# A change to a kernel

A Trainium2 kernel in raw Bass. Each change is traced through the code before it is run; then its result is given, and at the end why.

## The inputs

From the reference program:

~~~python
D_MODEL = 1024
BATCH = 1
SEQ = 256
DEPTH = 2
DEC_BATCH = 8
DEC_SEQ = 4
PAST_LEN = 2048
PAGE_SIZE = 128
A_WIDTH = D_MODEL
A_GROUPS = 8
A_GROUP_DIM = A_WIDTH // A_GROUPS
A_CHUNK = 128
R_HEADS = 4
R_QK_DIM = D_MODEL // R_HEADS
R_V_DIM = 2 * R_QK_DIM
R_QK_WIDTH = R_HEADS * R_QK_DIM
R_V_WIDTH = R_HEADS * R_V_DIM
R_CHUNK = 128
ROPE_BASE = 10000.0
IN_COLS = 2 * A_WIDTH + 2 * R_QK_WIDTH + 2 * R_V_WIDTH + 2 * D_MODEL
N_GROUPS = 4
EXPERTS_PER_GROUP = 8
N_EXPERTS = N_GROUPS * EXPERTS_PER_GROUP
TOP_K = 2
EXPERT_DIM = 256
EPS = 1e-6
kernel_name = "hybrid_gmlp_retention_hmoe_decode_step"
_drawn_inputs = setup_inputs
def setup_inputs(seed: int = 0) -> dict:
    key = jax.random.key(seed)
    ks = jax.random.split(key, 24)
    nrm = jax.random.normal
    D = D_MODEL
    f32 = jnp.float32
    return {
        "x_prompt": nrm(ks[0], (BATCH, SEQ, D), f32),
        "x_sample": nrm(ks[1], (DEC_BATCH, DEC_SEQ, D), f32),
        "state_ret": 0.05 * nrm(ks[2], (DEPTH, DEC_BATCH, R_HEADS, R_QK_DIM, R_V_DIM), f32),
        "c_prompt": nrm(ks[3], (BATCH, D), f32),
        "c_sample": nrm(ks[4], (DEC_BATCH, D), f32),
        "w_mod": 0.5 * D ** -0.5 * nrm(ks[5], (DEPTH, D, 6 * D), f32),
        "b_mod": 0.02 * nrm(ks[6], (DEPTH, 6 * D), f32),
        "norm1_g": 1.0 + 0.02 * nrm(ks[7], (DEPTH, D), f32),
        "w_in": D ** -0.5 * nrm(ks[8], (DEPTH, D, IN_COLS), f32),
        "ln_v_g": 1.0 + 0.02 * nrm(ks[9], (DEPTH, A_WIDTH), f32),
        "ln_v_b": 0.02 * nrm(ks[10], (DEPTH, A_WIDTH), f32),
        "w_s": A_CHUNK ** -0.5 * nrm(ks[11], (DEPTH, A_GROUPS, A_CHUNK, A_CHUNK), f32),
        "b_s": 1.0 + 0.02 * nrm(ks[12], (DEPTH, A_GROUPS, A_CHUNK), f32),
        "w_a_out": A_WIDTH ** -0.5 * nrm(ks[13], (DEPTH, A_WIDTH, D), f32),
        "w_b_out": R_V_WIDTH ** -0.5 * nrm(ks[14], (DEPTH, R_V_WIDTH, D), f32),
        "w_o": D ** -0.5 * nrm(ks[15], (DEPTH, D, D), f32),
        "norm2_g": 1.0 + 0.02 * nrm(ks[16], (DEPTH, D), f32),
        "w_router_group": D ** -0.5 * nrm(ks[17], (DEPTH, D, N_GROUPS), f32),
        "b_router_group": 0.01 * nrm(ks[18], (DEPTH, N_GROUPS), f32),
        "w_router_expert": D ** -0.5 * nrm(ks[19], (DEPTH, D, N_EXPERTS), f32),
        "b_router_expert": 0.01 * nrm(ks[20], (DEPTH, N_EXPERTS), f32),
        "w_gate": D ** -0.5 * nrm(ks[21], (DEPTH, N_EXPERTS, D, EXPERT_DIM), f32),
        "w_up": D ** -0.5 * nrm(ks[22], (DEPTH, N_EXPERTS, D, EXPERT_DIM), f32),
        "w_down": EXPERT_DIM ** -0.5 * nrm(ks[23], (DEPTH, N_EXPERTS, EXPERT_DIM, D), f32),
        "final_g": 1.0 + 0.02 * nrm(jax.random.fold_in(key, 99), (D,), f32),
    }
def setup_inputs(seed=0):
    import zlib
    import numpy as np
    out = dict(_drawn_inputs(seed))
    spreads = {}
    factors = {'ln_v_g': 2.761,
     'ln_v_b': 2.86,
     'b_s': 7.474,
     'norm2_g': 3.329,
     'b_router_group': 8.0,
     'b_router_expert': 6.963,
     'final_g': 2.856}
    for name, (base, spread) in spreads.items():
        noise = np.random.default_rng([zlib.crc32(name.encode()), seed]).standard_normal(out[name].shape)
        drawn = base * np.exp(spread * noise) if base else spread * noise
        out[name] = __import__('jax').numpy.asarray(drawn.astype(out[name].dtype))
    for name, factor in factors.items():
        out[name] = (out[name] * factor).astype(out[name].dtype)
    return out
~~~

## The kernel

This version passes the check below. Parts that the changes do not touch are left out, as marked.

~~~python
import math
from contextlib import ExitStack
import numpy as np
import concourse.bass as bass
from concourse import mybir
D = 1024
SEQ = 256
DEPTH = 2
NB, NT = 8, 4
NS = NB * NT
TOK = SEQ + NS
PAST = 2048
P = 128
KT = D // P
HEADS, DK, DV = 4, 256, 512
QKW, VW = HEADS * DK, HEADS * DV
GROUPS, PER_GROUP, FE = 4, 8, 256
NE = GROUPS * PER_GROUP
ROWS = 1 + NB
EPS = 1e-6
SLOT = 4096
RING = 4
CAP = 64
OCAP = 128
PACK = 2 * TOK
HEAD = TOK + CAP
TAIL = PACK - HEAD
HGW = PACK + OCAP
PAIRS = NE // 2
NOVER = (2 * TOK) // (CAP + 1)
MODS = 12
# ... lines 32 to 37 left out
TOKEN_SLOTS = len(SLOT_STEPS)
MOE_SLOTS = NE // 2 * 3
LAYER_SLOTS = TOKEN_SLOTS + MOE_SLOTS
AHEAD = 6
def layer_steps(l):
    early = [("mod", (0, i)) for i in range(4)] + [("fold", "start"), ("scale", 1), ("affine", 1)] if l == 0 else [("affine", 1)]
    begin = [("rstd", 1)] + early
    gmlp = (
        [("v", 0), ("v", 1), ("u", 0), ("lnfold", 0), ("u", 1), ("lnfold", 1)]
# ... lines 47 to 60 stand in the diff
        + [("gr", 0), ("st", 0), ("gr", 1), ("st", 1), ("gr", 2), ("st", 2), ("gr", 3), ("st", 3)]
        + [("r1", 0), ("gb", 0), ("st", 4), ("y", 0), ("kt", 1), ("sc", 1), ("st", 5), ("r1", 1), ("y", 1)]
        + [("kt", 2), ("sc", 2), ("st", 6), ("r1", 2), ("y", 2), ("kt", 3), ("sc", 3), ("st", 7), ("r1", 3), ("y", 3)]
# ... lines 64 to 83 stand in the diff
}
FOLD_OF = {m: (l, name, n) for (l, name), group in GROUPS_OF_MODS.items() for n, m in enumerate(group)}
YBANK = 7
def tiles_of(step, l):
    kind, i = step
    if kind in ("v", "vr", "gr"):
        return ["p0", "p1", "s"]
    if kind in ("u", "ga", "a", "q", "k", "gb", "o"):
# ... lines 92 to 98 left out
    if kind == "r1":
        return ["r0", "r1", "y0"]
# ... lines 101 to 112 stand in the diff
    return ["t"]
# ... lines 114 to 118 left out
for _l in range(DEPTH):
    if _l == 0:
        use((0, "ss1"), YBANK)
    for _s in STEPS[_l]:
# ... lines 123 to 126 left out
        for _g in (g for g, group in GROUPS_OF_MODS.items() if _s == ("mod", group[0])):
            use((_g, "modt"), YBANK)
        for _t in tiles_of(_s, _l):
# ... lines 130 to 137 stand in the diff
                use((_l, _s, "modp"), _n)
            use((_l + 1, "ss1"), 2)
# ... lines 140 to 146 left out
        kind, i = _s
# ... lines 148 to 150 left out
        elif _s in SLOT_OF:
# ... lines 152 to 154 left out
    for _p in range(PAIRS):
# ... lines 156 to 171 left out
    l, step = key
# ... lines 173 to 178 left out
CONSTS = {}
# ... lines 180 to 186 stand in the diff
    ("drow", NE), ("dhalf", NE),
# ... lines 188 to 190 left out
CW = _at
CFIRST = P + ROWS + 1
PFIRST = 6 * KT + 2 * KT
PARAMS = {}
# ... lines 195 to 201 left out
PW = _at
def decay(head):
    return math.log1p(-(2.0 ** (-5 - head)))
def constants():
    f = np.float32
    c = np.zeros((P, CW), f)
    def put(name, value):
        at, width = CONSTS[name]
        c[:, at:at + width] = np.asarray(value, f).reshape(P, width)
    p = np.arange(P)
# ... lines 212 to 217 stand in the diff
    inv_freq = np.power(f(10000.0), -np.arange(half, dtype=f) / f(half)).astype(f)
    pos = np.concatenate([np.arange(SEQ), np.tile(PAST + np.arange(NT), NB)]).astype(f)
# ... lines 220 to 224 left out
    scale = DK ** -0.5
# ... lines 226 to 254 left out
SG_AT = VV_AT + 2 * VW + DV
# ... lines 256 to 262 left out
SAMPLES = slice(SEQ, TOK)
TTILES = ((0, P), (1, P), (2, NS))
def build(nc, stream, consts, params, x_in, c_in, gfin, y_out, state_out, state_sample_out, v_out):
    f32, i32 = mybir.dt.float32, mybir.dt.int32
    ALU, ACT, AX = mybir.AluOpType, mybir.ActivationFunctionType, mybir.AxisListType
    with ExitStack() as ctx:
        def sb(name, shape, dt=f32):
            return ctx.enter_context(nc.sbuf_tensor(name, shape, dt))
        def sem(name):
            return ctx.enter_context(nc.semaphore(name))
        ring = [sb(f"ring{r}", [P, SLOT]) for r in range(RING)]
        cst = sb("cst", [P, CW])
        prm = sb("prm", [P, PW])
        xT = sb("xT", [P, KT, TOK])
        hT = sb("hT", [P, KT, TOK])
        cT = sb("cT", [P, KT, 32])
        mods = sb("mods", [P, DEPTH, 6 * KT, ROWS])
        bias_next = sb("bias_next", [P, 6 * KT])
# ... lines 281 to 287 stand in the diff
        stats = sb("stats", [P, 2, 6])
        moments = sb("moments", [P, 4, 2])
        rstd = sb("rstd", [P, 2])
# ... lines 291 to 300 left out
        gfs = sb("gfs", [P, KT])
        ovd = sb("ovd", [P, KT * TOK])
        slotcol = sb("slotcol_now", [P, 1])
        ps = [ctx.enter_context(nc.psum_tensor(f"ps{b}", [P, 512], f32)) for b in range(8)]
        def C(name):
            at, width = CONSTS[name]
            return cst[:, at:at + width]
        def R(name):
            at, width = PARAMS[name]
            return prm[:, at:at + width]
        def cut(ap, *shape):
            if len(shape) == 1:
                return ap
            names = "abc"[:len(shape)]
            return ap.rearrange(f"p ({' '.join(names)}) -> p {' '.join(names)}", **dict(zip(names, shape)))
# ... lines 316 to 334 left out
        place = [0]
        def X(*shape):
            at = place[0]
            place[0] += int(np.prod(shape))
            return W(at, *shape)
        xs = [W(0, KT, P)]
        ovw = work[:, KT * P:KT * P + SLOT]
        psel = X(3, PACK)
        htok = X(3, D)
        place[0] = KT * P + SLOT
        square = {1: W(place[0], KT, TOK), 2: W(SG_AT, KT, TOK)}
        hg = X(KT, HGW)
# ... lines 347 to 359 left out
        g4, g4b, eg, col = X(3, 4), X(3, 4), X(3, 4), X(16, 3)
        oh12, cnt, slots, picked = X(2, 3, NE), X(3, NE), X(3, NE), X(3, NE)
# ... lines 362 to 367 stand in the diff
        acc_ready = [sem(f"acc_ready{b}") for b in range(8)]
# ... lines 369 to 372 left out
        rest_loaded = sem("rest_loaded")
        params_loaded = [sem(f"params_loaded{l}") for l in range(DEPTH)]
        head_next = sem("head_next")
# ... lines 376 to 381 stand in the diff
        samples_ready = sem("samples_ready")
# ... lines 383 to 402 left out
        sel_ready = sem("sel_ready")
# ... lines 404 to 414 left out
        def bank(key):
            return TILES[key][0]
        def wait_reads(eng, keys, free=None):
            least = {}
            for key in keys:
                b, u = TILES[key]
                least[b] = max(least.get(b, 0), u + 1)
            if free is not None:
                b, u = TILES[free]
                least[b] = max(least.get(b, 0), u)
            for b, value in least.items():
                if value > 0:
                    eng.wait_ge(acc_free[b], value)
        def wait_free(pe, key, reads=()):
            wait_reads(pe, reads, free=key)
            return ps[bank(key)]
        def wait_made(eng, key):
            b, u = TILES[key]
            eng.wait_ge(acc_ready[b], u + 1)
            return ps[b]
        def made(ins, key):
            ins.then_inc(acc_ready[bank(key)], 1)
        def taken(ins, key):
            ins.then_inc(acc_free[bank(key)], 1)
        def xs_of(p):
            return first_xs if p == 0 else xs[p % 2]
        def norm_of(l, n):
            return 2 * l + n - 1
        def tiles(l, step, names):
            return [(l, step, name) for name in names]
# ... lines 445 to 450 left out
        def _(sp):
            def load(n):
                sp.dma_start(ring[n % RING][:, :], row(stream, row_of(LOADS[n]))).then_inc(slot_loaded[n % RING], 16)
            sp.dma_start(cT[:, :, :], c_in).then_inc(c_loaded, 16)
            sp.dma_start(xT[:, :, :], x_in).then_inc(x_loaded, 16)
            sp.dma_start(prm[:, 0:PFIRST], params[0, :, 0:PFIRST]).then_inc(head_loaded, 16)
            sp.dma_start(bias_next[:, :], params[1, :, 0:6 * KT]).then_inc(head_loaded, 16)
# ... lines 458 to 467 stand in the diff
                else:
                    wait_made(sp, LAST_TILE[before])
                load(n)
            for half in range(4):
                sp.wait_ge(y_ready, 2 * half + 2)
                sp.dma_start(y_out[:, 2 * half:2 * half + 2, :], hT[:, 2 * half:2 * half + 2, :]).then_inc(y_stored, 16)
            sp.wait_ge(y_stored, 64)
        @block.gpsimd
        def _(pool):
            pool.memset(ones[:, :], 1.0).then_inc(setup_done, 1)
            pool.memset(novf[:, :], 0.0).then_inc(setup_done, 1)
            pool.wait_ge(rest_loaded, 32)
# ... lines 480 to 486 left out
                pool.tensor_tensor(rstd[:, m:m + 1], rstd[:, m:m + 1], C("half"), ALU.pow).then_inc(rstd_ready, 1)
            for l in range(DEPTH):
# ... lines 489 to 499 left out
                for step in STEPS[l]:
# ... lines 501 to 511 left out
                    elif kind == "st":
# ... lines 513 to 516 left out
                        pool.tensor_tensor(kzm[:, i % 2, :], kzs[:, :], C("zetas")[:, i:i + 1].broadcast_to([P, DK]), ALU.mult).then_inc(kzm_ready, 1)
# ... lines 518 to 520 left out
                    elif kind == "y":
                        inverse_root(l, n_var)
                        n_var += 1
                        wait_reads(pool, tiles(l, step, ("f0", "f1")))
                        pool.dma_start(row(state_out, l * HEADS + i), r1[:, i % 2, :, :].rearrange("p d e -> p (d e)")).then_inc(rf_stored, 16)
# ... lines 526 to 531 stand in the diff
                    pool.dma_start(prm[:, 0:PFIRST], params[l + 1, :, 0:PFIRST]).then_inc(head_next, 16)
                first = pool.value_load(novi[0:1, 0:1], min_val=0, max_val=DEPTH * NOVER)
                number = pool.value_load(novi[0:1, 1:2], min_val=0, max_val=NOVER)
                with pool.If(number > 0):
                    wait_made(pool, (l, ("pair", 0), f"g{KT // 2 - 1}"))
                    with pool.Fori(0, number) as n:
                        o = first + n
                        gu = pool.value_load(otab[0:1, 0, bass.ds(n, 1)], min_val=0, max_val=LAYER_SLOTS - 1)
                        dn = pool.value_load(otab[0:1, 1, bass.ds(n, 1)], min_val=0, max_val=LAYER_SLOTS - 1)
                        half = pool.value_load(otab[0:1, 2, bass.ds(n, 1)], min_val=0, max_val=1)
                        halves = stream.rearrange("s p (q w) -> s q p w", q=2)
                        pool.wait_ge(over_gu_made, o + 1)
                        pool.dma_start(ovw, row(stream, l * LAYER_SLOTS + gu)).then_inc(over_gu_loaded, 16)
# ... lines 545 to 552 left out
        def _(pe):
            pending = []
            def mm(out, lhsT, rhs, start, stop, **k):
                return nc.tensor.matmul(out, lhsT, rhs, start=start, stop=stop, **k)
            def transposed(out, in_, ident):
                return mm(out, in_, ident, True, True, is_transpose=True)
            def slot(l, key):
                n = LOAD_AT[l, key]
                pe.wait_ge(slot_loaded[n % RING], 16 * (n // RING + 1))
                return ring[n % RING]
            def ss(m, key, f):
                if f == 0:
                    wait_free(pe, key)
                pe.wait_ge(square_ready, m * KT + f + 1)
                last = mm(ps[bank(key)][:, 0:TOK], ones[:, :], square[2 - (m + 1) % 2][:, f, :], f == 0, f == KT - 1)
                if f == KT - 1:
                    made(last, key)
            def feature_major(l, step, act, k_tiles=KT, cols=4, reads=()):
                w = cut(slot(l, step)[:, :], k_tiles, cols * P)
                for c in range(cols):
                    out = wait_free(pe, (l, step, f"c{c}"), reads if c == 0 else ())
# ... lines 574 to 581 stand in the diff
                for tt in range(2):
# ... lines 583 to 596 left out
            def fold_pending(group=None):
# ... lines 598 to 604 left out
                for c in range(4):
                    at = (4 * n + c) * ROWS
# ... lines 607 to 609 left out
            def mod_product(l, step):
                w = cut(slot(l, step)[:, :], KT, 512)
                out = wait_free(pe, (l, step, "modp"))
                for half in range(2):
                    for j in range(4):
                        last = mm(out[32 * j:32 * j + 32, :], cT[:, 2 * j + half, :], w[:, 2 * j + half, :],
                                  half == 0, half == 1, skip_group_check=True)
# ... lines 617 to 626 stand in the diff
                    out = wait_free(pe, key)
                    made(mm(out[:, 0:TOK], yslot[:, ft * P:ft * P + P], pt[:, p % 2, :], True, True), key)
# ... lines 629 to 631 left out
            for l in range(DEPTH):
                for step in STEPS[l]:
# ... lines 634 to 641 left out
                    elif step == ("rstd", 1):
                        if l == 0:
# ... lines 644 to 650 stand in the diff
                        if l == 0 and step == ("u", 0):
                            pe.wait_ge(rest_loaded, 32)
# ... lines 653 to 756 left out
                    elif kind == "bt":
                        out = wait_free(pe, (l, step, "t"))
                        tt, q = i // 4, i % 4
                        for c in range(4):
                            last = transposed(out[:, c * P:c * P + P], sg[:, tt, q * DV + c * P:q * DV + c * P + P], C("ident"))
                        made(last, (l, step, "t"))
# ... lines 763 to 786 stand in the diff
                        for tt, rows in TTILES:
                            mm(out, ones[0:rows, :], to_tiles(above[0:rows, tt, :], 3), tt == 0, False, skip_group_check=True)
                        mm(out[:, 0, :], C("tri"), cnt[:, 0, :], False, False, skip_group_check=True)
# ... lines 790 to 811 stand in the diff
                    out = wait_free(pe, (l, pair, "gu"))
                    w = [cut(slot(l, ("pair", p, q))[:, :], KT, 512) for q in range(2)]
                    for k in range(KT):
                        for q in range(2):
                            last = mm(out[64 * q:64 * q + 64, :], xs_of(p)[:, k, CAP * q:CAP * q + CAP], w[q][:, k, :],
# ... lines 817 to 828 stand in the diff
                            made(mm(cut(out[:, 0:4 * rows], 4, rows), ones[0:rows, :], diag[0:rows, 4 * tt:4 * tt + 4, 0:rows], True, True), (l, pair, f"bc{tt}"))
# ... lines 830 to 832 left out
                        with pe.If(number > 0):
                            wait_reads(pe, tiles(l, pair, [f"g{n}" for n in range(KT // 2)] + ["bc0", "bc1", "bc2"]))
# ... lines 835 to 861 left out
                        wait_reads(pe, tiles(l, ("pair", p - 1), ("y0", "y1")))
# ... lines 863 to 871 left out
                    for half in range(2):
                        out = wait_free(pe, (l, pair, f"y{half}"), [(l, pair, "t")])
# ... lines 874 to 881 left out
                wait_reads(pe, tiles(l, ("pair", PAIRS - 1), ("y0", "y1")))
                pe.wait_ge(pt_ready, l * PAIRS + PAIRS)
                for ft in range(KT):
# ... lines 885 to 894 stand in the diff
            def apply(out, in_, func, **k):
                return act.activation(out, in_, func, **k)
# ... lines 897 to 900 left out
            def square_of(m, f):
# ... lines 902 to 905 left out
                apply(square[2 - (m + 1) % 2][:, f, :], xT[:, f, :], ACT.Square).then_inc(square_ready, 1)
            def load_sqrt():
                apply(spare[:, :], C("eps"), ACT.Sqrt)
            def root(key):
                out = wait_made(act, key)
                taken(apply(rms, out[:, 0:TOK], ACT.Sqrt, scale=1.0 / D, bias=C("eps")), key)
# ... lines 912 to 917 left out
            def windows(l, p):
                if p == 0:
                    act.wait_ge(offsets_ready, l + 1)
                    wait_reads(act, tiles(l, ("gather", 0), [f"g{k}" for k in range(KT)]))
                if p == 1:
                    wait_reads(act, tiles(l, ("pair", 0), [f"g{k}" for k in range(KT // 2)]))
                    act.wait_ge(tables_ready, l + 1)
                at = [act.value_load(offi[0:1, 2 * p + q:2 * p + q + 1], min_val=0, max_val=PACK) for q in range(2)]
                for q in range(2):
                    last = apply(xs_of(p)[:, :, CAP * q:CAP * q + CAP], hg[:, :, bass.ds(at[q], CAP)], ACT.Copy)
                last.then_inc(xs_ready, 1)
            act.wait_ge(c_loaded, 16)
            apply(cT[:, :, :], cT[:, :, :], ACT.Silu).then_inc(silu_c_ready, 1)
            act.wait_ge(head_loaded, 48)
            load_sqrt()
            for l in range(DEPTH):
                n_var = 3
                for step in STEPS[l]:
# ... lines 936 to 938 left out
                    elif kind == "rstd":
# ... lines 940 to 946 stand in the diff
                        shift = 0 if i == 1 else 3 * KT
                        for k in range(KT):
                            act.wait_ge(scaled_ready, m * KT + k + 1)
                            apply(hT[:, k, 0:SEQ], hT[:, k, 0:SEQ], ACT.Identity, scale=scaled[:, k, 0:1],
                                  bias=mod_of(l)[:, shift + k, 0:1]).then_inc(affine_ready, 1)
# ... lines 952 to 1015 left out
                    elif kind == "o":
                        if i == 0:
# ... lines 1018 to 1029 stand in the diff
                            if n == 0:
                                apply(eg, g4, ACT.Exp).then_inc(exp_out, 1)
                            else:
                                apply(col[:, 8, :], col[:, 7, :], ACT.Exp).then_inc(exp_out, 1)
# ... lines 1034 to 1038 left out
                for p in range(PAIRS):
                    pair = ("pair", p)
# ... lines 1041 to 1049 stand in the diff
                        act.wait_ge(tables_ready, l + 1)
                        first = act.value_load(novi[0:1, 0:1], min_val=0, max_val=DEPTH * NOVER)
                        number = act.value_load(novi[0:1, 1:2], min_val=0, max_val=NOVER)
                        with act.If(number > 0):
                            wait_reads(act, tiles(l, pair, [f"g{k}" for k in range(KT // 2)]))
                            with act.Fori(0, number) as n:
                                o = first + n
                                at = act.value_load(otab[0:1, 3, bass.ds(n, 1)], min_val=0, max_val=PACK)
                                act.wait_ge(over_gu_made, o + 1)
                                apply(xs[0][:, :, :], hg[:, :, bass.ds(at, OCAP)], ACT.Copy).then_inc(over_xs_ready, 1)
                                act.wait_ge(over_gu_made, o + 2)
                                silu_gate(ps[2][:, :], over_hid, 4).then_inc(over_hidden, 1)
                                act.wait_ge(over_hidden, o * TURNS + 4)
# ... lines 1063 to 1083 stand in the diff
                dve.drain()
# ... lines 1085 to 1091 left out
            def layer_norm(rows, n, l, gain, offset):
# ... lines 1093 to 1098 left out
                dve.tensor_tensor(rows, rows, offset, ALU.add).then_inc(ln_ready, 1)
# ... lines 1100 to 1104 left out
            def take_mods(group):
                l, first = GROUPS_OF_MODS[group][0]
                n = 4 * len(GROUPS_OF_MODS[group])
                bias = (R("bmod") if l == 0 else bias_next)[:, 4 * first:4 * first + n].rearrange("p (f o) -> p f o", o=1).broadcast_to([P, n, ROWS])
                out = wait_made(dve, (group, "modt"))
                taken(dve.tensor_tensor(mod_of(l)[:, 4 * first:4 * first + n, :], cut(out[:, 0:n * ROWS], n, ROWS), bias, ALU.add), (group, "modt"))
                settle()
# ... lines 1112 to 1119 stand in the diff
                wait_reads(dve, [key])
                dve.reciprocal(rms, rms)
                settle()
            def samples(l, n, part):
                shift = 0 if n == 1 else 3 * KT
                hs = by_sequence(hT[:, :, :])
                if part == 0:
                    each = rms[:, SAMPLES].rearrange("p (o t) -> p o t", o=1).broadcast_to([P, KT, NS])
# ... lines 1128 to 1132 left out
            def prompt(k):
                dve.tensor_tensor(hT[:, k, 0:SEQ], xT[:, k, 0:SEQ], rms[:, 0:SEQ], ALU.mult).then_inc(scaled_ready, 1)
            def gated_add(out, gate, f, key, n):
# ... lines 1136 to 1138 left out
                settle()
# ... lines 1140 to 1151 stand in the diff
                dve.scalar_tensor_tensor(pt[:, buf, :], rows4[:, 1, :], slotcol[:, :], rows4[:, 3, :], ALU.is_equal, ALU.mult)
# ... lines 1153 to 1160 left out
            def spread(ap, n):
# ... lines 1162 to 1177 left out
            best, gi, gsum, gw, m1, i1, i2 = (col[:, n, :] for n in range(7))
# ... lines 1179 to 1185 stand in the diff
                dve.tensor_tensor(g4, groups, spread(best, GROUPS), ALU.subtract).then_inc(exp_in, 1)
# ... lines 1187 to 1200 left out
                each = e12.rearrange("p c (t o) -> p c t o", o=1).broadcast_to([P, 2, 3, NE])
# ... lines 1202 to 1207 left out
            def places(l):
# ... lines 1209 to 1225 left out
                dve.tensor_copy(nbb[0:NE, :], diff[0:NE, 2:3].broadcast_to([NE, P])).then_inc(counts_ready, 1)
# ... lines 1227 to 1234 left out
                settle()
# ... lines 1236 to 1242 stand in the diff
                key = (l, ("gather", 0), "ob")
# ... lines 1244 to 1300 left out
            for l in range(DEPTH):
                n_var = 3
                for step in STEPS[l]:
# ... lines 1304 to 1310 left out
                    elif kind == "rstd":
# ... lines 1312 to 1317 left out
                        else:
                            invert((l, f"ss{i}"))
                            for k in range(KT):
                                prompt(k)
# ... lines 1322 to 1327 stand in the diff
                                samples(l, i, part_n)
                                settle()
                    elif step == ("v", 1):
                        dve.wait_ge(rest_loaded, 32)
                        dve.wait_ge(params_loaded[l], 16)
# ... lines 1333 to 1389 left out
                            dve.tensor_tensor(y1, x1, C("cos"), ALU.mult)
                            dve.tensor_tensor(y2, x1, C("sin"), ALU.mult)
                            dve.tensor_tensor(rope[:, 0, :], x2, C("sin"), ALU.mult)
                            dve.tensor_tensor(rope[:, 1, :], x2, C("cos"), ALU.mult)
# ... lines 1394 to 1474 left out
                    taken(dve.tensor_tensor(hid[:, :, :], hid[:, :, :], up, ALU.mult), (l, pair, "gu"))
                    if p == 0:
                        wait_reads(dve, tiles(l, pair, ("bc0", "bc1", "bc2")))
# ... lines 1478 to 1510 left out
                    taken(dve.tensor_copy(yslot[:, 512:1024], out[:, :]), (l, pair, "y1"))
# ... lines 1512 to 1523 left out
                settle()
# ... lines 1525 to 1532 stand in the diff
def kernel(**inputs):
# ... lines 1534 to 1543 left out
    starts, at = {}, 0
# ... lines 1545 to 1548 left out
        for (kind, i), n in SLOT_OF.items():
# ... lines 1550 to 1573 left out
    params = np.zeros((DEPTH + 1, P, PW), f)
# ... lines 1575 to 1578 left out
        def put(name, value):
            at, width = PARAMS[name]
            params[ll][:, at:at + width] = value.reshape(P, width)
# ... lines 1582 to 1596 left out
        put("wr", k_tiles(router))
# ... lines 1598 to 1626 left out
~~~

## The check

Each version is built for the chip and then run in the instruction-level simulator with its race detector on. The run must end, and the outputs must be finite and agree with the reference within bounds. A version can fail by a data race, a semaphore race, a deadlock, NaN or inf, wrong values, a read of memory that it has not written, or a refusal by the build. The simulator fills memory that was never written with NaN and refuses most reads of bytes that still belong to an earlier tile.

## Change 1, to the kernel above

~~~diff
--- before.py
+++ after.py
@@ -47,14 +47,12 @@
         + [("mix", i) for i in range(4)] + [("mixs", j) for j in range(4)]
         + [("ga", 0), ("ga", 1), ("a", 0), ("a", 1)]
     )
-    late = [("mod", (l, i)) for i in range(4 if l == 0 else AHEAD, 10)]
+    late = [("mod", (l, i)) for i in (range(4, MODS) if l == 0 else range(AHEAD, 10))]
     columns = [(kind, i) for kind in ("q", "k") for i in range(2)] + [("vr", i) for i in range(4)]
     spread = []
     for n, step in enumerate(columns):
-        spread.append(step)
-        if n < len(late):
-            spread.append(late[n])
-        if n == len(late):
+        spread += [step] + late[n:n + 1]
+        if n == min(len(late), len(columns) - 1):
             spread += [("fold", "token"), ("scale", 2)]
     retention = (
         [("kts", 0), ("scs", 0), ("kt", 0), ("sc", 0)]
@@ -64,20 +62,19 @@
         + [("ysum", 0), ("gb", 1), ("bts", 0)] + [("bt", i) for i in range(8)]
         + [("b", i) for i in range(4)]
     )
-    more = [("mod", (1, i)) for i in range(4)] if l == 0 else []
+    ahead = [("mod", (1, i)) for i in range(4)] if l == 0 else [("mod", (1, 10)), ("mod", (1, 11)), ("busy", 4), ("busy", 3)]
+    group = ("fold", "next" if l == 0 else "gate")
     route = (
-        [("ssq", 2), ("o", 0), ("o", 1), ("mod", (l, 10)), ("rstd", 2), ("affine", 2), ("mod", (l, 11))] + more[0:1]
-        + [("fold", "gate"), ("logits", 0), ("htok", 0)] + more[1:2] + [("place", 0)] + more[2:4]
-        + [("gather", 0), ("offsets", 0)] + [("fold", "next")] * (l == 0)
+        [("ssq", 2), ("o", 0), ("o", 1), ahead[0], ("rstd", 2), ahead[1], ("affine", 2), ("logits", 0), ("htok", 0)]
+        + [ahead[2], ("place", 0), ahead[3], ("gather", 0), ("offsets", 0), group]
     )
     return begin + gmlp + spread + retention + route
 STEPS = [layer_steps(l) for l in range(DEPTH)]
 LAST_MODS = [[("mod", (1, i)) for i in range(4, AHEAD)], []]
 GROUPS_OF_MODS = {
     (0, "start"): [(0, i) for i in range(4)],
-    (0, "token"): [(0, i) for i in range(4, 10)],
+    (0, "token"): [(0, i) for i in range(4, MODS)],
     (1, "token"): [(1, i) for i in range(AHEAD, 10)],
-    (0, "gate"): [(0, 10), (0, 11)],
     (1, "gate"): [(1, 10), (1, 11)],
     (0, "next"): [(1, i) for i in range(4)],
     (0, "last"): [(1, i) for i in range(4, AHEAD)],
@@ -101,12 +98,12 @@
     if kind == "y":
         return ["y1", "f0", "f1"]
     if kind == "htok":
-        return [f"h{j}" for j in range(6)]
+        return ["lgt"] + [f"h{j}" for j in range(5)]
     if kind == "place":
         return ["pos", "cnt"]
     if kind == "gather":
         return [f"g{k}" for k in range(KT // 2)] + ["ob"] + [f"g{k}" for k in range(KT // 2, KT)]
-    if kind in ("ysum", "offsets", "ssq", "scale", "affine", "fold", "rstd"):
+    if kind in ("ysum", "offsets", "ssq", "scale", "affine", "fold", "rstd", "busy"):
         return []
     if kind == "logits":
         return ["lg"]
@@ -130,8 +127,9 @@
             use((_l, _s, _t), turn % 7)
             turn += 1
     for _p in range(PAIRS):
-        late = [(f"g{k}", 5 + k % 3) for k in range(KT // 2)] + [("bc0", 2), ("bc1", 3), ("bc2", 4)] if _p == 0 else []
-        for _t, _b in [("gu", _p % 2)] + late + [("t", 2), ("y0", 3), ("y1", 4)]:
+        early = [(f"g{k}", 4 + k) for k in range(4)] if _p == 0 else []
+        late = [("bc0", 2), ("bc1", 3), ("bc2", 1)] if _p == 0 else []
+        for _t, _b in early + [("gu", _p % 2)] + late + [("t", 2), ("y0", 3), ("y1", 4)]:
             use((_l, ("pair", _p), _t), _b)
         if _p == PAIRS - 1:
             for _n, _s in enumerate(LAST_MODS[_l]):
@@ -180,7 +178,7 @@
 _at = 0
 for _name, _width in [
     ("ident", P), ("modfold", ROWS), ("eps", 1),
-    ("tri", P), ("tri_incl", P), ("fold", P), ("cos", TOK), ("sin", TOK),
+    ("tri", P), ("tri_incl", P), ("tri_copies", P), ("fold", P), ("cos", TOK), ("sin", TOK),
     ("decay", HEADS * P), ("xi", HEADS * P), ("xis", 2 * HEADS * NS), ("masks", P), ("mixmask", NS),
     ("zeta", HEADS), ("zetas", NB), ("iota", PACK), ("iota4", 4), ("iota8", 8), ("iota32", NE),
     ("base32", NE), ("slotcol", 1), ("half", 1), ("novr", NOVER), ("gurow", NE),
@@ -212,6 +210,7 @@
     put("ident", np.eye(P))
     put("modfold", (p[:, None] % NS == np.arange(ROWS)[None, :]))
     put("tri", p[:, None] < p[None, :])
+    put("tri_copies", p[:, None] < p[None, :] % NS)
     put("tri_incl", p[:, None] <= p[None, :])
     put("fold", (p[:, None] % NS == p[None, :] % NS) * 0.25)
     half = DK // 2
@@ -281,7 +280,6 @@
         scaled = sb("scaled", [P, KT, ROWS])
         modp = sb("modp", [P, 2, 512])
         ones = sb("ones", [P, P])
-        brd = sb("brd", [P, 36])
         spare = sb("spare", [P, 1])
         work = sb("work", [P, WORK])
         rope = sb("rope", [P, 2, TOK])
@@ -362,6 +360,7 @@
         oh1, oh2 = oh12[:, 0, :, :], oh12[:, 1, :, :]
         diff, nbb, nn = X(NE), X(P), X(P)
         otf, obe, rowoff, vals, packed = X(4, NOVER), X(3, NE), X(NE), X(3, 4), X(2, 3)
+        lgs = X(3, P)
         assert place[0] <= WORK
         slot_loaded = [sem(f"slot_loaded{r}") for r in range(RING)]
         state_stored = [sem(f"state_stored{r}") for r in range(RING)]
@@ -376,6 +375,7 @@
         setup_done = sem("setup_done")
         silu_c_ready = sem("silu_c_ready")
         square_ready = sem("square_ready")
+        sum_ready = sem("sum_ready")
         scale_ready = sem("scale_ready")
         scaled_ready = sem("scaled_ready")
         affine_ready = sem("affine_ready")
@@ -458,10 +458,11 @@
             sp.dma_start(cst[:, 0:CFIRST], consts[:, 0:CFIRST]).then_inc(head_loaded, 16)
             for n in range(RING):
                 load(n)
-            sp.dma_start(cst[:, CFIRST:CW], consts[:, CFIRST:CW]).then_inc(rest_loaded, 16)
-            sp.dma_start(gfs[:, :], gfin).then_inc(rest_loaded, 16)
-            sp.dma_start(prm[:, PFIRST:PW], params[0, :, PFIRST:PW]).then_inc(params_loaded[0], 16)
             for n in range(RING, len(LOADS)):
+                if n == RING + 1:
+                    sp.dma_start(cst[:, CFIRST:CW], consts[:, CFIRST:CW]).then_inc(rest_loaded, 16)
+                    sp.dma_start(gfs[:, :], gfin).then_inc(rest_loaded, 16)
+                    sp.dma_start(prm[:, PFIRST:PW], params[0, :, PFIRST:PW]).then_inc(params_loaded[0], 16)
                 before = LOADS[n - RING]
                 if before in STATE_TURN:
                     sp.wait_ge(state_stored[n % RING], 16 * STATE_TURN[before])
@@ -526,6 +527,12 @@
                     elif kind == "ysum":
                         inverse_root(l, n_var)
                         n_var += 1
+                    elif kind == "o":
+                        for f in range(max(1, 4 * i), min(4 * i + 4, KT - 1)):
+                            pool.wait_ge(square_ready, norm_of(l, 2) * KT + f + 1)
+                            if f > 1:
+                                pool.drain()
+                            pool.tensor_tensor(square[2][:, 0, :], square[2][:, 0, :], square[2][:, f, :], ALU.add).then_inc(sum_ready, 1)
                 assert n_var == VARS
                 pool.wait_ge(tables_ready, l + 1)
                 if l + 1 < DEPTH:
@@ -574,8 +581,6 @@
                     for k in range(k_tiles):
                         last = mm(out[:, 0:TOK], w[:, k, c * P:c * P + P], act[:, k, :], k == 0, k == k_tiles - 1)
                     made(last, (l, step, f"c{c}"))
-                    if step[0] == "o" and 4 * step[1] + c >= 1:
-                        ss(norm_of(l, 2), (l, "ss2"), 4 * step[1] + c - 1)
             def token_major(l, step):
                 w = cut(slot(l, step)[:, :], KT, 512)
                 m = norm_of(l, 1)
@@ -617,10 +622,17 @@
                 made(last, (l, step, "modp"))
                 fold_pending()
                 pending.append((l, step))
-            def gather(out, k, cols):
-                for tt, rows in TTILES:
-                    last = mm(out, htok[0:rows, tt, k * P:k * P + P], psel[0:rows, tt, cols], tt == 0, tt == 2)
-                return last
+            def gather(keys, four, cols, at):
+                for k in range(4 * four, 4 * four + 4):
+                    out = wait_free(pe, keys[k % 4]) if at == 0 else ps[bank(keys[k % 4])]
+                    for tt in range(2):
+                        mm(out[:, at:at + cols.stop - cols.start], htok[:, tt, k * P:k * P + P], psel[:, tt, cols], tt == 0, False, skip_group_check=True)
+                for k in range(4 * four, 4 * four + 4):
+                    rows = slice(32 * (k % 4), 32 * (k % 4) + 32)
+                    out = ps[bank(keys[k % 4])][:, at:at + cols.stop - cols.start]
+                    last = mm(out, htok[rows, 2, four * P:four * P + P], psel[rows, 2, cols], False, True, skip_group_check=True)
+                    if at + 2 * (cols.stop - cols.start) > 512:
+                        made(last, keys[k % 4])
             def scatter(l, p, fts):
                 for ft in fts:
                     key = (l, ("pair", p), f"c{ft}")
@@ -644,7 +656,11 @@
                             for f in range(KT):
                                 ss(0, (0, "ss1"), f)
                     elif step == ("rstd", 2):
-                        ss(norm_of(l, 2), (l, "ss2"), KT - 1)
+                        out = wait_free(pe, (l, "ss2"))
+                        pe.wait_ge(sum_ready, (l + 1) * (KT - 2))
+                        mm(out[:, 0:TOK], ones[:, :], square[2][:, 0, :], True, False)
+                        pe.wait_ge(square_ready, norm_of(l, 2) * KT + KT)
+                        made(mm(out[:, 0:TOK], ones[:, :], square[2][:, KT - 1, :], False, True), (l, "ss2"))
                     elif kind in ("v", "vr", "gr"):
                         token_major(l, step)
                     elif kind in ("u", "ga", "q", "k", "gb"):
@@ -763,24 +779,33 @@
                     elif kind == "logits":
                         wr = cut(R("wr"), KT, 36)
                         m = norm_of(l, 2)
-                        out = cut(wait_free(pe, (l, step, "lg"))[:, 0:192], 3, 64)
-                        pe.wait_ge(scale_ready, m + 1)
-                        each = brd[0:36, :].rearrange("p (o e) -> p o e", o=1).broadcast_to([36, 3, 36])
-                        mm(out[:, :, 0:36], ones[0:36, :], each, True, False, skip_group_check=True)
+                        out = wait_free(pe, (l, step, "lg"))
                         pe.wait_ge(samples_ready, m + 1)
                         for k in range(KT):
                             pe.wait_ge(affine_ready, m * KT + k + 1)
-                            for tt, rows in TTILES:
-                                last = mm(out[0:rows, tt, 0:36], hT[:, k, tt * P:tt * P + rows], wr[:, k, :], False, k == KT - 1, skip_group_check=True)
+                            last = mm(out[0:36, 0:TOK], wr[:, k, :], hT[:, k, :], k == 0, k == KT - 1)
                         made(last, (l, step, "lg"))
                     elif kind == "htok":
-                        for j in range(6):
-                            tt, half = j // 2, j % 2
-                            rows = TTILES[tt][1]
+                        for j in range(5):
+                            if j == 1:
+                                out = wait_free(pe, (l, step, "lgt"), [(l, ("logits", 0), "lg")])
+                                for tt in range(3):
+                                    last = transposed(out[:, tt * 64:tt * 64 + 36], lgs[0:36, tt, :], C("ident")[0:36, 0:36])
+                                made(last, (l, step, "lgt"))
                             out = wait_free(pe, (l, step, f"h{j}"))
-                            for kk in range(4):
-                                last = transposed(out[0:rows, kk * P:kk * P + P], hT[:, 4 * half + kk, tt * P:tt * P + rows], C("ident"))
+                            if j < 4:
+                                tt, half = j // 2, j % 2
+                                for kk in range(4):
+                                    last = transposed(out[:, kk * P:kk * P + P], hT[:, 4 * half + kk, tt * P:tt * P + P], C("ident"))
+                            else:
+                                for half in range(2):
+                                    for kk in range(4):
+                                        last = mm(out[32 * kk:32 * kk + 32, half * P:half * P + P], hT[:, 4 * half + kk, SAMPLES], C("ident"),
+                                                  True, True, skip_group_check=True)
                             made(last, (l, step, f"h{j}"))
+                    elif kind == "busy":
+                        for _ in range(i):
+                            mm(ps[YBANK][:, :], ones[:, :], xT[:, 0:2, 0:SEQ], True, True)
                     elif kind == "place":
                         pe.wait_ge(counts_ready, l * 3 + 1)
                         out = cut(wait_free(pe, (l, step, "pos"))[:, 0:3 * NE], 3, NE)
@@ -790,22 +815,25 @@
                         mm(out[:, 1:3, :], ones[:, :], to_tiles(cnt[:, 0, :], 2), False, False, skip_group_check=True)
                         mm(out[:, 1, :], C("tri"), cnt[:, 1, :], False, False, skip_group_check=True)
                         mm(out[:, 2, :], ones[:, :], cnt[:, 1, :], False, False, skip_group_check=True)
-                        made(mm(out[:, 2, :], C("tri")[0:NS, :], cnt[0:NS, 2, :], False, True, skip_group_check=True), (l, step, "pos"))
+                        made(mm(out[:, 2, :], C("tri_copies")[0:NS, :], cnt[0:NS, 2, :], False, True, skip_group_check=True), (l, step, "pos"))
                         out = wait_free(pe, (l, step, "cnt"))
                         mm(out[0:NE, 0:1], cnt[:, 0, :], ones[:, 0:1], True, False)
                         mm(out[0:NE, 0:1], cnt[:, 1, :], ones[:, 0:1], False, False)
                         made(mm(out[0:NE, 0:1], cnt[0:NS, 2, :], ones[0:NS, 0:1], False, True), (l, step, "cnt"))
                     elif kind == "gather":
                         pe.wait_ge(sel_ready, l * 2 + 1)
-                        for k in range(KT):
-                            if k == KT // 2:
+                        for four in range(2):
+                            if four == 1:
                                 pe.wait_ge(counts_ready, l * 3 + 2)
                                 out = wait_free(pe, (l, step, "ob"))
                                 mm(out[:, 0:NE], nn[0:NE, :], C("tri")[0:NE, 0:NE], True, True)
                                 mm(out[:, NE:2 * NE], nbb[0:NE, :], C("tri")[0:NE, 0:NE], True, True)
                                 made(mm(out[:, 2 * NE:3 * NE], nbb[0:NE, :], C("tri_incl")[0:NE, 0:NE], True, True), (l, step, "ob"))
-                            out = wait_free(pe, (l, step, f"g{k}"), tiles(l, ("htok", 0), [f"h{j}" for j in range(6)]) if k == 0 else ())
-                            made(gather(out[:, 0:HEAD], k, slice(0, HEAD)), (l, step, f"g{k}"))
+                            else:
+                                wait_reads(pe, tiles(l, ("htok", 0), [f"h{j}" for j in range(5)]))
+                            gather(tiles(l, step, [f"g{k}" for k in range(4 * four, 4 * four + 4)]), four, slice(0, HEAD), 0)
+                        pe.wait_ge(sel_ready, l * 2 + 2)
+                        gather(tiles(l, ("pair", 0), [f"g{n}" for n in range(4)]), 0, slice(HEAD, PACK), 0)
                 for p in range(PAIRS):
                     pair = ("pair", p)
                     pe.wait_ge(xs_ready, l * PAIRS + p + 1)
@@ -817,12 +845,7 @@
                                       k == 0, k == KT - 1, skip_group_check=True)
                     made(last, (l, pair, "gu"))
                     if p == 0:
-                        pe.wait_ge(sel_ready, l * 2 + 2)
-                        for n in range(KT // 2):
-                            out = wait_free(pe, (l, pair, f"g{n}"))
-                            for k in (2 * n, 2 * n + 1):
-                                last = gather(out[:, k % 2 * TAIL:k % 2 * TAIL + TAIL], k, slice(HEAD, PACK))
-                            made(last, (l, pair, f"g{n}"))
+                        gather(tiles(l, pair, [f"g{n}" for n in range(4)]), 1, slice(HEAD, PACK), TAIL)
                         pe.wait_ge(counts_ready, l * 3 + 3)
                         for tt, rows in TTILES:
                             out = wait_free(pe, (l, pair, f"bc{tt}"))
@@ -885,10 +908,10 @@
                     scatter(l, PAIRS - 1, [ft])
                     if ft >= 3:
                         ss(m, key, ft - 3)
+                for f in range(KT - 3, KT):
+                    ss(m, key, f)
                 for step in LAST_MODS[l][1:]:
                     mod_product(l, step)
-                for f in range(KT - 3, KT):
-                    ss(m, key, f)
                 fold_pending()
         @block.scalar
         def _(act):
@@ -940,7 +963,8 @@
                         if i == 1 and l == 0:
                             for f in range(KT):
                                 square_of(0, f)
-                        root((l, f"ss{i}"))
+                        if i == 2 or l == 0:
+                            root((l, f"ss{i}"))
                     elif kind == "affine":
                         m = norm_of(l, i)
                         act.wait_ge(scale_ready, m + 1)
@@ -1018,12 +1042,19 @@
                             load_sqrt()
                         for f in range(4 * i, 4 * i + 4):
                             square_of(norm_of(l, 2), f)
+                    elif kind == "logits":
+                        out = wait_made(act, (l, step, "lg"))
+                        apply(lgs[0:36, 0:2, :], cut(out[0:36, 0:SEQ], 2, P), ACT.Identity, bias=R("br")[0:36, :])
+                        copies = cut(out[0:36, SAMPLES], 1, NS).broadcast_to([36, 4, NS])
+                        taken(apply(cut(lgs[0:36, 2, :], 4, NS), copies, ACT.Identity, bias=R("br")[0:36, :]), (l, step, "lg"))
                     elif kind == "htok":
-                        for j in range(6):
-                            tt, half = j // 2, j % 2
-                            rows = TTILES[tt][1]
+                        for j in range(5):
                             out = wait_made(act, (l, step, f"h{j}"))
-                            taken(apply(htok[0:rows, tt, half * 512:half * 512 + 512], out[0:rows, :], ACT.Copy), (l, step, f"h{j}"))
+                            if j < 4:
+                                tt, half = j // 2, j % 2
+                                taken(apply(htok[:, tt, half * 512:half * 512 + 512], out[:, :], ACT.Copy), (l, step, f"h{j}"))
+                            else:
+                                taken(apply(htok[:, 2, 0:2 * P], out[:, 0:2 * P], ACT.Copy), (l, step, f"h{j}"))
                     elif kind == "gather":
                         for n in range(2):
                             act.wait_ge(exp_in, l * 2 + n + 1)
@@ -1041,9 +1072,10 @@
                     out = wait_made(act, (l, pair, "gu"))
                     silu_gate(out[:, :], hid[:, :, :], 4).then_inc(silu_ready, 1)
                     if p == 0:
-                        for n in range(KT // 2):
+                        for n in range(4):
                             out = wait_made(act, (l, pair, f"g{n}"))
-                            taken(apply(hg[:, 2 * n:2 * n + 2, HEAD:PACK], cut(out[:, 0:2 * TAIL], 2, TAIL), ACT.Copy), (l, pair, f"g{n}"))
+                            both = hg.rearrange("p (h f) s -> p h f s", h=2)[:, :, n, HEAD:PACK]
+                            taken(apply(both, cut(out[:, 0:2 * TAIL], 2, TAIL), ACT.Copy), (l, pair, f"g{n}"))
                         for tt, rows in TTILES:
                             out = wait_made(act, (l, pair, f"bc{tt}"))
                             taken(apply(rows4[:, :, tt * P:tt * P + rows], cut(out[:, 0:4 * rows], 4, rows), ACT.Copy), (l, pair, f"bc{tt}"))
@@ -1063,21 +1095,24 @@
                                 apply(hidT[:, :], ps[3][:, 0:2 * P], ACT.Copy).then_inc(over_hidden, 1)
                                 act.wait_ge(over_down_made, o + 2)
                                 apply(yslot[:, 0:512], ps[4][:, :], ACT.Copy).then_inc(over_hidden, 1)
-                        windows(l, 1)
-                    if p + 2 < PAIRS:
+                    elif p + 2 < PAIRS:
                         windows(l, p + 2)
                     out = wait_made(act, (l, pair, "t"))
                     taken(apply(hidT[:, :], out[:, 0:2 * P], ACT.Copy), (l, pair, "t"))
+                    if p == 0:
+                        windows(l, 1)
                     out = wait_made(act, (l, pair, "y0"))
                     taken(apply(yslot[:, 0:512], out[:, :], ACT.Copy), (l, pair, "y0"))
+                    if p == 0:
+                        windows(l, 2)
                 for step in LAST_MODS[l][0:1]:
                     mod_out(l, step)
                 load_sqrt()
                 for f in range(KT):
                     square_of(norm_of(l + 1, 1), f)
+                root((l + 1, "ss1"))
                 for step in LAST_MODS[l][1:]:
                     mod_out(l, step)
-            root((DEPTH, "ss1"))
         @block.vector
         def _(dve):
             def settle():
@@ -1112,8 +1147,6 @@
             def scale(l, n):
                 at, gain = (KT, "g1") if n == 1 else (4 * KT, "g2")
                 gains = R(gain).rearrange("p (k o) -> p k o", o=1).broadcast_to([P, KT, ROWS])
-                if n == 2:
-                    dve.tensor_scalar(brd[0:36, :], C("ident")[0:36, 0:36], R("br")[0:36, :], None, ALU.mult)
                 dve.scalar_tensor_tensor(scaled[:, :, :], mod_of(l)[:, at:at + KT, :], 1.0, gains, ALU.add, ALU.mult).then_inc(scale_ready, 1)
                 settle()
             def invert(key):
@@ -1140,12 +1173,12 @@
                 dve.tensor_tensor(xT[:, f, SAMPLES], xT[:, f, SAMPLES], part_s, ALU.add).then_inc(x_ready, 1)
             def build_sel(l):
                 for cols in (slice(0, HEAD), slice(HEAD, PACK)):
-                    for tt, rows in TTILES:
-                        dve.tensor_scalar(psel[0:rows, tt, cols], C("iota")[0:rows, cols], packed[0:rows, 0, tt:tt + 1], None, ALU.is_equal)
+                    for tt in range(3):
+                        dve.tensor_scalar(psel[:, tt, cols], C("iota")[:, cols], packed[:, 0, tt:tt + 1], None, ALU.is_equal)
                     settle()
-                    for tt, rows in TTILES:
-                        sel = psel[0:rows, tt, cols]
-                        last = dve.scalar_tensor_tensor(sel, C("iota")[0:rows, cols], packed[0:rows, 1, tt:tt + 1], sel, ALU.is_equal, ALU.add)
+                    for tt in range(3):
+                        sel = psel[:, tt, cols]
+                        last = dve.scalar_tensor_tensor(sel, C("iota")[:, cols], packed[:, 1, tt:tt + 1], sel, ALU.is_equal, ALU.add)
                     last.then_inc(sel_ready, 1)
             def build_pt(buf):
                 dve.scalar_tensor_tensor(part, rows4[:, 0, :], slotcol[:, :], rows4[:, 2, :], ALU.is_equal, ALU.mult)
@@ -1179,7 +1212,7 @@
             delta, ex, m2, den = (col[:, n, :] for n in range(7, 11))
             i12, e12 = col[:, 5:7, :], col[:, 11:13, :]
             def choose(l):
-                key = (l, ("logits", 0), "lg")
+                key = (l, ("htok", 0), "lgt")
                 out = cut(wait_made(dve, key)[:, 0:192], 3, 64)
                 groups = out[:, :, 0:GROUPS]
                 first_largest(best, gi, g4b, groups, g4, C("iota4"))
@@ -1236,7 +1269,7 @@
                 dve.tensor_tensor(vals[:, :, 2], den, gw, ALU.mult)
                 settle()
                 dve.tensor_tensor(vals[:, :, 3], vals[:, :, 2], ex, ALU.mult)
-                wait_made(dve, (l, ("htok", 0), "h5"))
+                wait_made(dve, (l, ("htok", 0), "h4"))
                 dve.memset(hT[:, :, :], 0.0)
                 dve.memset(hg[:, :, PACK:HGW], 0.0)
             def offsets(l):
@@ -1322,6 +1355,8 @@
                                 if k < 3:
                                     settle()
                                     samples(l, i, k)
+                            if i == 1:
+                                take_mods((l - 1, "last"))
                     elif kind == "affine":
                         if l == 0 and i == 1:
                             for part_n in (1, 2):
@@ -1525,8 +1560,6 @@
                 for ft in range(KT):
                     key = (l, ("pair", PAIRS - 1), f"c{ft}")
                     gated_add(wait_made(dve, key), gate, ft, key, norm_of(l + 1, 1))
-                if LAST_MODS[l]:
-                    take_mods((l, "last"))
             invert((DEPTH, "ss1"))
             for k in range(KT):
                 dve.scalar_tensor_tensor(hT[:, k, :], xT[:, k, :], gfs[:, k:k + 1], rms, ALU.mult, ALU.mult).then_inc(y_ready, 1)
~~~

### Trace

Step 1. Hunks in order.
- Schedule: `late` covers mods 4..11 in layer 0. `route` has new `ahead` steps, a `busy` kind, and one `group` fold at the very end.
- Mod groups: `(0, "gate")` merges into `(0, "token")`.
- Tiles: `htok` becomes `lgt` + h0..h4. `busy` has none. Pair 0's `g0..g3` move to banks 4..7 and precede `gu`; `bc2` goes to bank 1.
- Constants: `tri_copies` added. `brd` removed, `lgs` added (3*128 words in `work`). Semaphore `sum_ready` added.
- SP: rest and params loads move to n == RING + 1.
- Pool: sums squares 1..6 into `square[2][:, 0, :]`.
- PE: `ss` leaves `feature_major`. `gather` works on four banks with samples as 32-row tiles. `rstd` 2 has two matmuls. `logits` is transposed, `lgt` transposes back, `busy` writes `ps[YBANK]`, and the tail gather is split between step `gather` and pair 0.
- PE tail: the last `ss` calls precede the `LAST_MODS[l][1:]` products.
- ACT: root of `ss1` moves to layer end. `logits` biasing is new, h4 copies 256 columns, `windows` are reordered.
- DVE: `brd` write gone, `psel` built on 128 rows, `choose` reads `lgt`, `take_mods` of `last` moves to the next `rstd`.

Step 2. Spread loop. Layer 0: 8 columns and late mods 4..11. n=0 appends q0 and mod 4; n=3 appends k1 and mod 7; n=7 appends vr3 and mod 11, then `n == min(8, 7)` puts the fold there. Layer 1: late has 4 mods (6..9), and the fold falls at n=4. All mods are folded, so nothing is pending at `route`.

Step 3. Pool square sum. i=0 gives f=1,2,3; i=1 gives range(4, 7) = 4,5,6. That is 6 increments per layer, and PE waits `(l + 1) * (KT - 2)` = 6, then 12. At f=1 Pool waits `square_ready` at m*8+2, so squares 0 and 1 are written; ACT is strict FIFO. `pool.drain()` separates the read-modify-writes, and each Q7 core reads only its own partitions. Square 7 is added by PE after m*8+8. `norm_of(l, 2)` is odd, so `square[2]` is the buffer ACT writes. The counts agree.

Step 4. Logits. `out[0:36, 0:TOK]` is 288 columns of one bank, with K=128 from `wr[:, k, :]`. ACT writes `lgs[0:36]` with the per-partition bias `R("br")`, and samples are repeated four times. PE reads `lgs` after `wait_free(... [(l, ("logits", 0), "lg")])`, which is ACT's `taken`. The three transposes write 36 columns at 0, 64, 128 on 128 partitions, so `choose` finds all rows defined. Rows 32..127 of tile 2 are copies, which is why `tri_copies` masks with `p % NS`.

Step 5. New gather arithmetic. HEAD = 288+64 = 352 and TAIL = 576-352 = 224. Head: 0 + 704 > 512, so each k is made. Tail at 0: 448, not made; tail at 224: 672, made. So each pair `g` tile is made once. Sample row tile k%4 reads partitions 32*(k%4), the same for `htok` and `psel`, and h4 wrote feature 4*half+kk at partitions 32*kk. Each row tile has its own bank. The second half's first matmul has start=True, which clears bits but not the finished first half, as the Trainium skill's PSUM page states. The values close.

Step 6. When may the tail gather open its banks? `early = [(f"g{k}", 4 + k) for k in range(4)]` gives g0..g3 banks 4, 5, 6, 7, and bank 7 is YBANK. The same bank holds the group tile: `use((_g, "modt"), YBANK)`, registered when the step is `("mod", group[0])`. In layer 0 that is `("mod", (1, 0))`, which is `ahead[0]`, inside STEPS[0]. The pair loop registers g3 afterwards, so g3's index in bank 7 is greater than that of `((0, "next"), "modt")`.

Step 7. Does PE fold that group before it opens g3? The layer 0 order is o1, mod(1,0), rstd 2, mod(1,1), affine, logits, htok, mod(1,2), place, mod(1,3), gather, offsets, fold next. `mod_product` ends with `fold_pending()` and then `pending.append((l, step))`, so mod(1,3) is appended after the fold call within its own step. It is still pending when `gather` begins. The gather branch is printed whole and holds no fold.

Step 8. Follow PE inside `gather` at layer 0. It finishes the head for both fours, waits `sel_ready` >= 2, then calls `gather(tiles(l, ("pair", 0), ...), 0, slice(HEAD, PACK), 0)`. With at == 0 every k runs `wait_free(pe, keys[k % 4])`. k=0,1,2 use banks 4, 5, 6, whose earlier tiles are route tiles with readers on other engines. At k=3, `least[b] = max(least.get(b, 0), u)` makes PE wait for `acc_free[7]` >= u, which counts the release of the `next` modt tile.

Step 9. Who gives that increment? Only `take_mods`: `taken(dve.tensor_tensor(mod_of(l)...), (group, "modt"))`, after `wait_made(dve, (group, "modt"))`. The group cannot be whole until mod(1,3)'s four columns are folded, and that happens on PE at `("fold", "next")`, two steps beyond `gather`. PE waits for DVE, DVE waits for a PE instruction queued behind the wait. In the earlier version the tail gather stood in the pair loop, after the fold step, so bank 7 was free to be released. The bodies of `use` and `fold_pending` and PE's handling of the fold kind are partly left out, but the printed order of registration, append and step leaves no earlier place for the last fold. The cycle does not depend on timing.

Step 10. `busy` in layer 1. mod(1,10) is appended at `ahead[0]`; `mod_product` for mod(1,11) calls `fold_pending()`, which puts ten's fold into columns 0..35 of the modt tile in bank 7. Then `mm(ps[YBANK][:, :], ones[:, :], xT[:, 0:2, 0:SEQ], True, True)` overwrites all 512 columns before `take_mods` reads them. That would spoil gate features 0..511 with finite numbers. It lies a layer later than step 9, so it is not reached.

Step 11. Remaining places. The SP move: constants are queued before load 5, and SP waits only for load 0's consumer (n=4), which is early work; PE's `rest_loaded` wait at `("u", 0)` comes later, and Pool's stands behind both `setup_done` increments. ACT's `windows` order 0, 1, 2, 3... keeps `xs_ready` in sequence. `take_mods` of `last` at layer 1's `rstd` 1 uses bank 3, folded by the last `fold_pending()` of layer 0. Nothing there comes ahead of the stall.

Step 12. Weighing. The bank 7 wait in layer 0's tail gather is certain on every schedule and is met first; the `busy` overwrite would give wrong values in layer 1 only if the run got there. The forecast is a hang: PE sits on `acc_free[7]`, DVE on `acc_ready[7]`, and the rest queue behind them.

Verdict before the run: it deadlocks (chance of passing: 6 in 100).

### Result

The version deadlocked.

~~~text
DeadlockException: Deadlock detected!
simulate(): machine quiescent with 49 timeline(s) still parked — deadlock:
  core 0 I-169: parked on SemWait { wait: SyncWait { sync_type: semaphore, id: 108, ant_name: Some("acc_ready0"), wait_mode: sem_ge_imm, wait_value: Some(36), wait_reg: None }, receive_overhead_ns: 0 }
  core 0 I-2962: parked on SemWait { wait: SyncWait { sync_type: semaphore, id: 123, ant_name: Some("acc_free7"), wait_mode: sem_ge_imm, wait_value: Some(6), wait_reg: None }, receive_overhead_ns: 29 }
  core 0 I-655: parked on SemWait { wait: SyncWait { sync_type: semaphore, id: 151, ant_name: Some("x_ready"), wait_mode: sem_ge_imm, wait_value: Some(9), wait_reg: None }, receive_overhead_ns: 8 }
[cut]
~~~

## Trying a fix

Steps 6 to 9 found it: `acc_free7` at 6 is PE's wait to open `g3` in bank 7, behind the `next` group's unfolded tile. Banks 3 to 6 hold neither the `next` nor the `gate` group's tile, so the early tail gather can stay. `busy` must also spare step 10's fold columns.

~~~diff
--- before.py
+++ after.py
@@ -128,5 +128,5 @@
             turn += 1
     for _p in range(PAIRS):
-        early = [(f"g{k}", 4 + k) for k in range(4)] if _p == 0 else []
+        early = [(f"g{k}", 3 + k) for k in range(4)] if _p == 0 else []
         late = [("bc0", 2), ("bc1", 3), ("bc2", 1)] if _p == 0 else []
         for _t, _b in early + [("gu", _p % 2)] + late + [("t", 2), ("y0", 3), ("y1", 4)]:
@@ -805,6 +805,6 @@
                             made(last, (l, step, f"h{j}"))
                     elif kind == "busy":
-                        for _ in range(i):
-                            mm(ps[YBANK][:, :], ones[:, :], xT[:, 0:2, 0:SEQ], True, True)
+                        for _ in range(2 * i):
+                            mm(ps[YBANK][:, SEQ:2 * SEQ], ones[:, :], xT[:, 0, 0:SEQ], True, True)
                     elif kind == "place":
                         pe.wait_ge(counts_ready, l * 3 + 1)
~~~

The four tail tiles keep distinct banks, and their earlier tiles are released without a later PE instruction. `bc1` then shares bank 3 with `g0`, which ACT copies first. The `gate` group's 72 columns lie below `busy`'s columns 256 to 511. The main risks are an unseen dependence in left-out lines, a complaint about the re-opened bank in the tail gather, or a later race that the stall hid. Chance of passing: 77 in 100.

The patched version passed the check.

The run confirms that the two hunks together pass; the patched version was not run on a chip. Neither hunk was tested alone. The bank move cures the cycle and keeps the early tail gather. It gives up separate banks for `g0` and `bc1`: both now use bank 3. Another possible cure, not tried, is to keep bank 7 and open the first tail half only after the fold step. That `acc_free7` at 6 is `g3`, and that earlier tiles need no later PE work, rests partly on left-out lines.

## Why change 1 failed

`wait_free` makes PE wait until every earlier tile of the bank is released. On an in-order queue, such a wait must not stand ahead of the instruction that completes one of those tiles. The earlier kernel also had a `g` tile of pair 0 in bank 7 (`g2`, by `5 + k % 3`), but opened it in the pair loop, after the fold. The semaphore cycle would hang a chip too (not run).

The second fault is one of data: a matmul with `True, True` overwrites the columns that it names, so such filler matmuls in a bank with an unread tile must keep off that tile's columns. Their start flag also clears the bank's written-bits in the quadrants that they write, so no accumulation may be open there.

The trace in hindsight. The forecast of a deadlock was right. Steps 6 to 9 decided it and hold.

Steps 6 and 9 leaned on left-out bodies of `use` and `fold_pending`. A stall before layer 0's pair additions agrees with `x_ready` parked at 9, since the `o` additions give eight increments.

Step 10's second fault, `busy` writing `ps[YBANK][:, :]` over columns 0..35 of the gate tile, was not reached in the failing run, and no run showed it alone. The patched version writes columns 256 to 511, while the gate tile ends at column 71 (2 * 4 * 9 = 72 columns).

To carry over. When a change opens a PSUM tile earlier on an in-order queue, list the earlier tiles of its bank and check that every instruction of that queue on which their release depends, directly or through another engine, stands before the new wait.
